# A change to a kernel

A Trainium2 kernel in Tile. Each change is traced through the code before it is run; then its result is given, and at the end why.

## The inputs

From the reference program:

~~~python
D_MODEL = 2048
BATCH = 1
SEQ = 512
DEPTH = 1
DEC_BATCH = 8
DEC_SEQ = 4
PAST_LEN = 2048
PAGE_SIZE = 128
GLA_WIDTH = D_MODEL // 2
N_GLA_HEADS = 4
GLA_DV = GLA_WIDTH // N_GLA_HEADS
GLA_DK = GLA_DV // 2
GLA_KEY_WIDTH = N_GLA_HEADS * GLA_DK
GLA_GATE_RANK = 16
GLA_GATE_NORM = 16.0
GLA_CHUNK = 16
ATT_WIDTH = D_MODEL - GLA_WIDTH
N_ATT_HEADS = 8
ATT_HEAD_DIM = ATT_WIDTH // N_ATT_HEADS
DILATED_CONFIGS = ((128, 1), (512, 4), (2048, 16))
MAX_WINDOW = 2048
SUB_WINDOW = 128
ATT_BLOCK = 128
D_FF = 4 * D_MODEL
RMS_EPS = 1e-6
IN_COLS = 2 * GLA_KEY_WIDTH + 2 * GLA_WIDTH + GLA_GATE_RANK + 3 * ATT_WIDTH
kernel_name = 'hymba_gla_dilated_alibi_decode_step'
_first_inputs = setup_inputs
_narrow_inputs = setup_inputs
~~~

The reference program's inputs, by name, type and shape:

~~~text
x_prompt: float32 [1, 512, 2048]
x_sample: float32 [8, 4, 2048]
cache_k_win: float32 [1, 8, 2048, 8, 128]
cache_v_win: float32 [1, 8, 2048, 8, 128]
state_gla: float32 [1, 8, 4, 128, 256]
attn_norm_w: float32 [1, 2048]
w_in: float32 [1, 2048, 6160]
w_gk_up: float32 [1, 16, 512]
b_gk: float32 [1, 512]
gla_norm_w: float32 [1, 256]
att_out_norm_w: float32 [1, 1024]
w_out: float32 [1, 2048, 2048]
ffn_norm_w: float32 [1, 2048]
w_up: float32 [1, 2048, 8192]
w_down: float32 [1, 8192, 2048]
final_norm_w: float32 [2048]
~~~

## The kernel

This version passes the check below. Parts that the changes do not touch are left out, as marked.

~~~python
from contextlib import ExitStack
import numpy as np
import concourse.bass as bass
import concourse.tile as tile
from concourse import mybir
F32 = mybir.dt.float32
R32 = mybir.dt.float32r
U8 = mybir.dt.uint8
AF = mybir.ActivationFunctionType
OP = mybir.AluOpType
AX = mybir.AxisListType
D = 2048
NTOK = 544
SEQ = 512
HALF = 272
EPS = 1e-6
QSCALE = 128.0 ** -0.5
SLOPES = [2.0 ** -(h + 1) for h in range(8)]
VE = 4
NCH = 32
NROW = 320
NKV = 3
NSLOT = 70
DEBUG = 0
PROG = [0]
SQP = 0
NSQ = 2
LNEXP = "natural_log_exp_and_others"
TH_R = 1500
BG2 = 1
SG_R = 2.0
SG_R2 = 1.5
SG_C = 60
NG_A = 1
NG_G = 2
POOL_M = 15
TH_G = 2000
TH_S = 1000
LAG = 10000
NG = 2
NS = 2
MARKS = None
NRAW = 3
NWH = 3
NSLOT2 = 7
POOL_SUB = 96
LEVELS = [64, 32, 16, 8, 4, 2, 1]
GQ, GK, GV, GG, GLR, AQ, AK, AV = 0, 512, 1024, 2048, 3072, 3088, 4112, 5136
def in_blocks():
    order = []
    for g in range(2):
        order += [("q", 4 * g + i, AQ + 128 * (4 * g + i)) for i in range(4)]
        for i in range(4):
            h = 4 * g + i
            order += [("k", h, AK + 128 * h), ("v", h, AV + 128 * h)]
    for h in range(4):
        order += [("gq", h, GQ + 128 * h), ("gk", h, GK + 128 * h)]
        order += [("gv", 2 * h + j, GV + 256 * h + 128 * j) for j in range(2)]
    order += [("gg", j, GG + 128 * j) for j in range(8)]
    return order
def width(ap):
    n = 1
    for x in ap.shape[1:]:
        n *= x
    return n
class Engine:
    def __init__(self, engine, key, clk):
        self.engine, self.key, self.clk = engine, key, clk
    def __getattr__(self, name):
        f = getattr(self.engine, name)
        def call(*a, **k):
            if self.key != "P":
                self.clk[self.key] = max(self.clk[self.key], self.clk["P"] - self.clk["lag"])
            self.clk[self.key] += self.cost(name, a, k)
            return f(*a, **k)
        return call
    def cost(self, name, a, k):
        n = width(a[1] if name == "tensor_reduce" else a[0])
        if self.key == "P":
            if name == "transpose":
                return 109
            if a[1].dtype == R32:
                return 116
            return 1.68 * n if n >= 128 else 426
        if self.key == "S":
            return 100 + 0.83 * n
        if self.key == "G":
            return 120 + 2.25 * n
        if name == "tensor_copy" or name == "memset":
            return 60 + 0.7 * n
        if name == "reciprocal":
            return 60 + 6.3 * n
        return 65 + 1.07 * n + (65 if k.get("accum_out") is not None else 0)
def body(nc, tc, A):
    with ExitStack() as ctx:
        _body(ctx, nc, tc, A)
def _body(ctx, nc, tc, A):
    pool = ctx.enter_context(tc.tile_pool(name="sb", bufs=1))
    psum = ctx.enter_context(tc.tile_pool(name="ps", bufs=1, space=bass.MemoryType.PSUM))
    ctx.enter_context(tc.manual_schedule())
    bank = [psum.tile([128, 512], F32, name=f"bank{i}") for i in range(8)]
    mbank = bank[:4]
    bfree = list(bank[4:])
    def balloc():
        return bfree.pop(0)
    def brel(*bs):
        bfree.extend(bs)
    kvctx = ExitStack()
    kvpool = kvctx.enter_context(tc.tile_pool(name="kv", bufs=NKV))
    nfree, nfree2 = [NSLOT], [0]
    cnt = [0]
    pool2 = []
    home = {}
    def alloc(dt=F32):
        cnt[0] += 1
        n = f"b{cnt[0]}"
        if nfree[0]:
            nfree[0] -= 1
            t = pool.tile([128, NTOK], dt, name=n, tag="blk", bufs=NSLOT)
            home[id(t)] = (t, nfree)
        elif nfree2[0]:
            nfree2[0] -= 1
            t = pool2[0].tile([128, NTOK], dt, name=n, tag="blk2", bufs=NSLOT2)
            home[id(t)] = (t, nfree2)
        else:
            raise SystemExit(f"no slots at {slot[0]}")
        return t
    def rel(*ts):
        for t in ts:
            home.pop(id(t))[1][0] += 1
    def room():
        return nfree[0] + nfree2[0]
    def kv_done():
        kvctx.close()
        pool2.append(ctx.enter_context(tc.tile_pool(name="sb2", bufs=NSLOT2)))
        nfree2[0] = NSLOT2
    vtok = pool.tile([128, 4, 256], F32, name="vtok")
    ktok = pool.tile([128, 4, 128], F32, name="ktok")
    AT = pool.tile([128, 4, 128], F32, name="AT")
    ST = pool.tile([128, 4, 256], F32, name="ST")
    cst = pool.tile([128, 546], F32, name="cst")
    ones = pool.tile([128, 128], F32, name="ones")
    msk = pool.tile([128, 8, 128], U8, name="msk")
    nw = pool.tile([128, 58], F32, name="nw")
    st = pool.tile([128, 64], F32, name="st")
    las = pool.tile([32, 128], F32, name="las")
    tas = pool.tile([32, 128], F32, name="tas")
    ktS = pool.tile([128, 4, 32], F32, name="ktS")
    dlS = pool.tile([128, 4, 8], F32, name="dlS")
    ident = cst[:, 0:128]
    tri = cst[:, 128:256]
    tri4 = cst[:32, 256:288]
    bmask = cst[:, 288:544].rearrange("p (b t) -> p b t", b=8)
    slope_c = cst[:, 544:546]
    clk = {"lag": 0.0, "V": 0.0, "S": 0.0, "G": 0.0, "P": 0.0}
    V, S, G, P = (Engine(e, k, clk) for e, k in ((nc.vector, "V"), (nc.scalar, "S"), (nc.gpsimd, "G"), (nc.tensor, "P")))
    W = []
    order = in_blocks()
    for i in range(len(order)):
        for hf in range(2):
            W.append(A["win"][i, hf])
    n_in = len(W)
    wo_seq = [(0, 0), (1, 0), (0, 1), (1, 1)]
    for nb in range(2, 16):
        wo_seq += [(nb, 0), (nb, 1)]
    for nb, hf in wo_seq:
        W.append(A["wout"][nb, hf])
    for g in range(8):
        for nb in range(8):
            for hf in range(2):
                W.append(A["wup"][g * 8 + nb, hf])
        for nb in range(32 if g == 7 else 16):
            W.append(A["wdn"][g, nb % 16])
    loaded = [0]
    def load():
        i = loaded[0]
        if i < len(W):
            raws[i] = pool.tile([128, 8, 128], F32, name=f"raw{i}", tag="raw", bufs=NRAW)
            nc.sync.dma_start(raws[i], W[i])
        loaded[0] += 1
    raws, whm, wlm = {}, {}, {}
    def split_q(i, q):
        h = whm[i, q] = pool.tile([128, 4, 128], R32, name=f"wh{i}_{q}", tag="wh", bufs=NWH)
        l = wlm[i, q] = pool.tile([128, 4, 128], R32, name=f"wl{i}_{q}", tag="wl", bufs=NWH)
        r = raws[i][:, 4 * q:4 * q + 4, :]
        clk["lag"] = 1e9
        S.activation(h, r, AF.Copy)
        (G if 4 <= i < POOL_SUB and POOL_M >> (i % 2 * 2 + q) & 1 else V).tensor_sub(l, r, h.bitcast(F32))
        clk["lag"] = 0.0
        spl[i, q] = clk["G" if 4 <= i < POOL_SUB and POOL_M >> (i % 2 * 2 + q) & 1 else "V"]
    def half(t, hf):
        return t[:, hf * HALF:(hf + 1) * HALF]
    def wops(i):
        return (lambda c: whm[i, c // 4][:, c % 4, :]), (lambda c: wlm[i, c // 4][:, c % 4, :])
    def mm(pb, w, x, start, stop, hs=(0, 1)):
        for hf in hs:
            r = P.matmul(pb[hf][:, :HALF], w, half(x, hf), start=start, stop=stop)
        if MARKS is not None:
            MARKS.append((slot[0], r.ins.name))
    spl = {}
    slot = [0]
    later = []
    gens = []
    sgens = []
    def defer(n, fn):
        later.append((slot[0] + n, fn))
    def begin():
        due = [f for s, f in later if s <= slot[0]]
        later[:] = [(s, f) for s, f in later if s > slot[0]]
        for f in due:
            f()
    def step(lst, k=0):
        while k < len(lst):
            g = lst[k]
            try:
                if next(g) != "wait":
                    return True
                k += 1
            except StopIteration:
                lst.remove(g)
        return False
    def backlog():
        return max(clk["V"], clk["S"]) - clk["P"]
    def bg(n=1):
        if DEBUG:
            print("slot", slot[0], "room", room(), "bl", int(backlog()), {k: int(v / 1e3) for k, v in clk.items()}, [g.__name__ for g in gens[:3]], len(sgens), PROG)
        while clk["V"] + 1000 < clk["P"] + TH_S and step(sgens):
            pass
        n = 0
        for g in list(gens):
            if n >= NG or backlog() > TH_G:
                break
            if rdy.get(id(g), 0) > clk["P"] + TH_R:
                continue
            try:
                if next(g) != "wait":
                    n += 1
                    rdy[id(g)] = max(clk[e] for e in "VSG")
            except StopIteration:
                gens.remove(g)
    rdy = {}
    mrot = [0]
    def mpair():
        i = mrot[0]
        mrot[0] ^= 1
        return mbank[2 * i], mbank[2 * i + 1]
    def put_x(dst_h, dst_l, src, scale=None):
        if scale is None:
            S.activation(dst_h, src, AF.Copy)
            V.tensor_sub(dst_l, src, dst_h.bitcast(F32))
        else:
            S.activation(dst_h, src, AF.Copy, scale=scale)
            V.scalar_tensor_tensor(dst_l, src, scale, dst_h.bitcast(F32), op0=OP.mult, op1=OP.subtract)
# ... lines 254 to 256 left out
    def xload(c):
        nc.sync.dma_start(xraw[c], A["xT"][c])
    wraw = {}
    def w0load(n, d):
        t = wraw[n, d] = alloc()
        nc.sync.dma_start(t[:, :512], A["win"][n, d // 2][:, (d % 2) * 512:(d % 2) * 512 + 512])
# ... lines 263 to 276 left out
    loaded[0] = 6
# ... lines 278 to 283 left out
    X = []
    sqt = [alloc() for _ in range(NSQ)]
    def xsplit(c):
        xh, xl = alloc(R32), alloc(R32)
        put_x(xh, xl, xraw[c], nw[:, c:c + 1])
        X.append((xh, xl))
    def xsquare(c):
        eng, acc = ((G, ssA), (V, ssB))[c % 2]
        sq = acc if c < 2 else sqt[c % NSQ]
        if SQP >> (c % 8) & 1:
            G.tensor_mul(sq, xraw[c], xraw[c])
        else:
            S.activation(sq, xraw[c], AF.Square)
        if c >= 2:
            eng.tensor_add(acc, acc, sq)
        rel(xraw[c])
    W0 = {}
    def w0split(n, d):
        h, l = W0[n, d] = alloc(R32), alloc(R32)
        r = wraw[n, d][:, :512]
        S.activation(h[:, :512], r, AF.Copy)
        V.tensor_sub(l[:, :512], r, h[:, :512].bitcast(F32))
        rel(wraw[n, d])
    B = {}
    r_bc = alloc()
    def rsq(dst, ps, n, t, y):
        S.activation(y, ps, AF.Ln, scale=1.0 / n, bias=st[:, 63:64])
        V.tensor_scalar(dst, ps, 1.0 / n, EPS, op0=OP.mult, op1=OP.add)
        S.activation(y, y, AF.Exp, scale=-0.5)
        V.tensor_mul(t, y, y)
        V.scalar_tensor_tensor(t, t, -0.5, dst, op0=OP.mult, op1=OP.mult)
        V.scalar_tensor_tensor(dst, t, 1.5, y, op0=OP.add, op1=OP.mult)
    def rms_r(dst, srcs, n, banks):
        t, y = alloc(), alloc()
        for hf in range(2):
            for i, s in enumerate(srcs):
                P.matmul(banks[hf][:, :HALF], ones, half(s, hf), start=i == 0, stop=i == len(srcs) - 1)
        for hf in range(2):
            rsq(half(dst, hf), banks[hf][:, :HALF], n, half(t, hf), half(y, hf))
        rel(t, y)
    KVS = {g: alloc() for g in range(2)}
    ready = {}
    def evac_in(idx, pb):
        kind, h, _ = order[idx]
        t = alloc()
        sc = QSCALE if kind in ("q", "gq") else 1.0
        for hf in range(2):
# ... lines 331 to 339 left out
    def is_ready(*keys):
        return all(k in ready and ready[k] < slot[0] for k in keys)
    AO = {}
    att_done = []
    tabs = {}
    def make_tab(h):
        tabs[h] = t = alloc()
        G.tensor_scalar(t[:, :512], Dt[:, :512], SLOPES[h], None, op0=OP.mult)
        G.tensor_add(t[:, :512], t[:, :512], Ct[:, :512])
    def att_prompt(h):
# ... lines 350 to 359 left out
        def scores(tb, b, off):
            W_ = (tb + 1) * 128
            P.matmul(b[:, off:off + W_], q[:, tb * 128:(tb + 1) * 128], k[:, :W_], start=True, stop=True)
        def zmax(tb, b, off):
            W_ = (tb + 1) * 128
            p = pt[tb] = alloc()
            V.tensor_tensor_reduce(p[:, :W_], b[:, off:off + W_], tab[:, 512 - W_:512], 1.0, -3e38, OP.add, OP.max,
                                   st[:, tb:tb + 1])
            V.tensor_scalar(st[:, 8 + tb:9 + tb], st[:, tb:tb + 1], -1.0, None, op0=OP.mult)
            S.activation(p[:, :W_], p[:, :W_], AF.Exp, bias=st[:, 8 + tb:9 + tb], accum_out=st[:, 4 + tb:5 + tb])
        def norm(tb):
            W_ = (tb + 1) * 128
            p = pt[tb]
            V.reciprocal(st[:, 12 + tb:13 + tb], st[:, 4 + tb:5 + tb])
            S.activation(p[:, :W_], p[:, :W_], AF.Copy, scale=st[:, 12 + tb:13 + tb])
        pT = {}
        def trans(tb, b, off):
            for sb in range(tb + 1):
                P.transpose(b[:, off + sb * 128:off + (sb + 1) * 128], pt[tb][:, sb * 128:(sb + 1) * 128], ident)
        while len(bfree) < 2:
            yield "wait"
        b0, b1 = balloc(), balloc()
# ... lines 382 to 393 left out
        b0, b1 = balloc(), balloc()
# ... lines 395 to 405 left out
        b0, b1 = balloc(), balloc()
# ... lines 407 to 416 left out
        b0, b1 = balloc(), balloc()
# ... lines 418 to 426 left out
        b0 = balloc()
        for tb in range(4):
# ... lines 429 to 440 left out
    def kvload(ap):
        kvn[0] += 1
        t = kvpool.tile([128, VE * NROW], F32, name=f"kv{kvn[0]}", tag="kv")
        nc.sync.dma_start(t, ap)
        return t
    def att_sample():
# ... lines 447 to 450 left out
        def prefetch():
            if seq:
                pend.append(kvload(seq.pop(0)))
        for _ in range(NKV - 1):
            prefetch()
        def dot(i0, i1, acc):
            PROG[0] += 1
            V.scalar_tensor_tensor(i0, i0, 1.0, i1, op0=OP.mult, op1=OP.mult, accum_out=acc)
# ... lines 459 to 542 left out
    Y = [None] * 16
# ... lines 544 to 558 left out
        b0, b1 = balloc(), balloc()
# ... lines 560 to 576 left out
    GO = {}
    GW = {}
    turn = [0]
    def gla(h):
# ... lines 581 to 595 left out
        S.activation(tas, tas, AF.Exp, scale=-1.0)
        S.activation(t[:, :512], t[:, :512], AF.Ln, bias=1.0)
        S.activation(tas, tas, AF.Ln, bias=1.0)
# ... lines 599 to 630 left out
        E = {}
        def lev_a(i):
            w = LEVELS[i]
            e = E[i] = alloc()
            ev = e[:, :SEQ].rearrange("p (n u w) -> p n u w", u=2, w=w)
            bw = bb[:, :SEQ].rearrange("p (n u w) -> p n u w", u=2, w=w)
            ref = bw[:, :, 0, w - 1:w].to_broadcast([128, SEQ // (2 * w), w])
            V.tensor_sub(ev[:, :, 1, :], bw[:, :, 1, :], ref)
            V.tensor_sub(ev[:, :, 0, :], ref, bw[:, :, 0, :])
            S.activation(e[:, :SEQ], e[:, :SEQ], AF.Exp)
        def lev_b(i):
            w = LEVELS[i]
            ev = E[i][:, :SEQ].rearrange("p (n u w) -> p n u w", u=2, w=w)
            for u, s in ((1, q), (0, k)):
                sv = s[:, :SEQ].rearrange("p (n u w) -> p n u w", u=2, w=w)
                V.tensor_mul(ev[:, :, u, :], ev[:, :, u, :], sv[:, :, u, :])
# ... lines 647 to 718 left out
        b0 = balloc()
# ... lines 720 to 723 left out
        s0 = [alloc() for _ in range(4)]
# ... lines 725 to 743 left out
        b0, b1, b2 = balloc(), balloc(), balloc()
# ... lines 745 to 763 left out
        vs = s0[0][:, 256:512]
# ... lines 765 to 772 left out
        b0 = balloc()
# ... lines 774 to 813 left out
        b0, b1 = balloc(), balloc()
# ... lines 815 to 837 left out
    def xmm(n, c):
        h, l = (w[:, c % 4 * 128:c % 4 * 128 + 128] for w in W0[n, c // 4])
        xh, xl = X[c]
        mm(pp[n], h, xh, c == 0, False)
        mm(pp[n], h, xl, False, False)
        mm(pp[n], l, xh, False, c == 15)
    b0, b1 = balloc(), balloc()
    for c in range(14):
        if c + 2 < 16:
            xsplit(c + 2)
        if c % 4 < 3 and c < 12:
            w0split(c % 4, c // 4 + 1)
        if c > 2:
            xsquare(c - 3)
        if c == 6:
            nc.sync.dma_start(Dt[:, :512], A["dc"][0])
            nc.sync.dma_start(Ct[:, :512], A["dc"][1])
            nc.sync.dma_start(Ds[:, :324], A["dcs"][0])
            nc.sync.dma_start(Cs[:, :324], A["dcs"][1])
        if c == 13:
            for k in range(c - 2, 16):
                xsquare(k)
            load()
        for n in range(3):
            xmm(n, c)
        if c % 4 == 3:
            for n in range(3):
                rel(*W0[n, c // 4])
    for n in range(3):
        xmm(n, 14)
        xmm(n, 15)
        if n == 0:
            split_q(6, 0)
            split_q(6, 1)
            rms_r(r_bc, [ssA, ssB], D, (b0, b1))
            rel(ssA, ssB, *sqt)
    brel(*pp[2])
    for n in range(3):
        evac_in(n, pp[n])
        rel(*W0[n, 3])
    slot[0] = 6
    mt = [alloc(), alloc()]
    for i in range(2):
        nc.sync.dma_start(mt[i][:, :512].rearrange("p (a b) -> p a b", a=4), A["msk"][:, 4 * i:4 * i + 4, :])
    def mask_cast():
        for i in range(2):
            V.tensor_copy(msk[:, 4 * i:4 * i + 4, :], mt[i][:, :512].rearrange("p (a b) -> p a b", a=4))
        rel(*mt)
    defer(2, mask_cast)
    sgens.append(att_sample())
    for h in range(8):
        gens.append(att_prompt(h))
    for h in range(4):
        gens.append(gla(h))
    gens.append(att_norm())
    def glr_block():
        tl = GW["a"] = alloc()
        GW["w"] = alloc()
        t2 = alloc(R32)
        nc.sync.dma_start(GW["w"][:33, :512], A["wgk"])
        rawg = tl[:, :256]
        hl = t2[:, :512].rearrange("p (c n) -> p c n", n=32)
        nc.sync.dma_start(rawg, A["wglr"])
        rg = rawg.rearrange("p (c n) -> p c n", n=16)
        S.activation(hl[:, :, 0:16], rg, AF.Copy)
        V.tensor_sub(hl[:, :, 16:32], rg, hl[:, :, 0:16].bitcast(F32))
        return tl, t2, hl
    def slot_main(i, pb, xs_, c0, first, last, evac=None, nbg=1, hs=(0, 1)):
        begin()
        while loaded[0] < i + NRAW:
            load()
        if (i, 0) not in whm:
            split_q(i, 0)
            split_q(i, 1)
        nx = i + 1 < len(W)
        if nx:
            split_q(i + 1, 0)
        h, l = wops(i)
        for q in range(2):
            clk["P"] = max(clk["P"], spl[i, q])
            for c in range(4 * q, 4 * q + 4):
                xh, xl = xs_[c0 + c]
                mm(pb, h(c), xh, first and c == 0, False, hs)
                mm(pb, h(c), xl, False, False, hs)
            if q or BG2:
                bg(nbg)
            for c in range(4 * q, 4 * q + 4):
                mm(pb, l(c), xs_[c0 + c][0], False, last and c == 7, hs)
            if q == 0 and nx:
                split_q(i + 1, 1)
        if evac is not None:
            evac(pb)
        slot[0] += 1
    att_tail = []
    for idx in range(3, len(order)):
        kind, h, _ = order[idx]
        if idx == 22:
            gl = glr_block()
        if kind == "gq" and h == 0:
            begin()
            pb = mpair()
            for c in range(16):
                for p in range(2):
                    for hf in range(2):
                        P.matmul(pb[hf][:32, :HALF], gl[2][:, c, :], half(X[c][p], hf),
                                 start=c == 0 and p == 0, stop=c == 15 and p == 1)
            glra = GW["a"]
            for hf in range(2):
                V.tensor_mul(half(glra, hf)[:32], pb[hf][:32, :HALF], half(r_bc, hf)[:32])
            V.memset(glra[32:33], 1.0)
            ready["glr"] = slot[0]
            rel(gl[1])
        pb = (b0, b1) if idx == 3 else mpair()
        slot_main(2 * idx, pb, X, 0, True, False)
        if idx == len(order) - 1:
            for c in range(8):
                rel(*X[c])
            fin_att = True
        slot_main(2 * idx + 1, pb, X, 8, False, True, evac=lambda pb, idx=idx: evac_in(idx, pb))
        if idx == 3:
            brel(b0, b1)
    for c in range(8, 16):
        rel(*X[c])
    rel(r_bc)
    def drain(cond, lst):
        n = 0
        while not cond():
            slot[0] += 1
            begin()
            clk["P"] = max(clk["P"], clk["V"], clk["S"])
            bg(2)
            n += 1
            assert n < 1000
        if DEBUG:
            print("drained", n)
    drain(lambda: att_fin[0], gens)
    def put_go(n):
        a, b = alloc(R32), alloc(R32)
        put_x(a, b, GO[n])
        rel(GO[n])
        Y[8 + n] = (a, b)
    X2 = [None] * 16
    xr = {}
    def xr_load(nb):
        if nb < 16:
            xr[nb] = alloc()
            nc.sync.dma_start(xr[nb], A["xT"][nb])
    ss2 = alloc()
    r2 = alloc()
    def evac_wo(nb):
        def f(pb):
            t = xr[nb]
            for hf in range(2):
                V.tensor_add(half(t, hf), pb[hf][:, :HALF], half(t, hf))
            a, b = alloc(R32), alloc(R32)
            put_x(a, b, t, nw[:, 16 + nb:17 + nb])
            X2[nb] = (a, b)
            if nb == 0:
                S.activation(ss2, t, AF.Square)
            else:
                q = alloc()
                S.activation(q, t, AF.Square)
                G.tensor_add(ss2, ss2, q)
                rel(q)
            def st_():
                nc.sync.dma_start(A["x2s"][nb], t)
                rel(t)
            defer(1, st_)
        return f
    xr_load(0)
    xr_load(1)
    wpb = {}
    base = n_in
    for s, (nb, hf) in enumerate(wo_seq):
        if hf == 0:
            wpb[nb] = mpair()
        if hf == 1 and nb == 0:
            drain(lambda: all(n in GO for n in range(8)), gens)
            for n in range(8):
                put_go(n)
        slot_main(base + s, wpb[nb], Y, 8 * hf, hf == 0, hf == 1, evac=evac_wo(nb) if hf else None, nbg=2)
        if hf == 1:
            xr_load(nb + 2)
        elif nb == 0:
            pass
    for a, b in Y:
        rel(a, b)
    base += len(wo_seq)
    begin()
    slot[0] += 1
    begin()
    acc = [alloc() for _ in range(16)]
    rel(GW["a"], GW["w"])
    def state_upd():
        kv = [0]
        for h in range(4):
            for b in range(8):
                sv, vb = sub[kv[0] % len(sub)]
                kv[0] += 1
                nc.sync.dma_start(sv, A["s0"][h][:, b * 256:(b + 1) * 256])
                nc.sync.dma_start(vb, A["vs"][h][4 * b:4 * b + 4, :].rearrange("t v -> (t v)")[None, :].to_broadcast([128, 1024]))
                yield
                V.tensor_scalar(sv, sv, dlS[:, h, b:b + 1], None, op0=OP.mult)
                for i in range(4):
                    V.scalar_tensor_tensor(sv, vb[:, i * 256:(i + 1) * 256], ktS[:, h, 4 * b + i:4 * b + i + 1], sv,
                                           op0=OP.mult, op1=OP.add)
                yield
                yield
                nc.sync.dma_start(A["gs"][h][:, b * 256:(b + 1) * 256], sv)
                yield
    sub = [(vtok.rearrange("p a b -> p (a b)")[:, i * 256:(i + 1) * 256], t.rearrange("p a b -> p (a b)"))
           for i, t in enumerate([ST])]
    su = state_upd()
    def x2load(nb):
        nc.sync.dma_start(acc[nb], A["x2s"][nb])
    for n in range(16):
        defer(4 + n // 2, lambda n=n: x2load(n))
    defer(13, lambda: gens.append(su))
    ah = [None] * 8
    b0, b1 = balloc(), balloc()
    r2done = [False]
    def evac_up(n):
        def f(pb):
            if not r2done[0]:
                rms_r(r2, [ss2], D, (b0, b1))
                rel(ss2)
                r2done[0] = True
            t = alloc()
            for hf in range(2):
                V.scalar_tensor_tensor(half(t, hf), pb[hf][:, :HALF], 0.0, half(r2, hf), op0=OP.max, op1=OP.mult)
            S.activation(t, t, AF.Square)
            ah[n] = (alloc(R32), alloc(R32))
            put_x(ah[n][0], ah[n][1], t)
            rel(t)
        return f
    ss3 = [alloc(), alloc()]
    sq3 = [alloc(), alloc()]
    def evac_dn(g, nb):
        def f(pb):
            for hf in range(2):
                V.tensor_add(half(acc[nb], hf), pb[hf][:, :HALF], half(acc[nb], hf))
        return f
    def evac_last(hf, nb):
        def f(pb):
            t = half(acc[nb], hf)
            V.tensor_add(t, pb[hf][:, :HALF], t)
            if nb:
                square(hf, nb - 1)
            if nb == 15:
                square(hf, nb)
        return f
    def square(hf, nb):
        t = half(acc[nb], hf)
        eng, a, q = ((V, ss3[0], sq3[0]), (G, ss3[1], sq3[1]))[nb % 2]
        a, q = half(a, hf), half(q, hf)
        if nb < 2:
            S.activation(a, t, AF.Square)
        else:
            S.activation(q, t, AF.Square)
            if nb < 15:
                eng.tensor_add(a, a, q)
        S.activation(t, t, AF.Copy, scale=nw[:, 32 + nb:33 + nb])
    r3, tt, yy = r2, alloc(), alloc()
    def final_r(hf):
        pb = (b0, b1)[hf][:, :HALF]
        for i, a in enumerate((ss3[0], ss3[1], sq3[1])):
            P.matmul(pb, ones, half(a, hf), start=i == 0, stop=i == 2)
        rsq(half(r3, hf), pb, D, half(tt, hf), half(yy, hf))
    def final_out(hf, nb):
        t = half(acc[nb], hf)
        V.tensor_mul(t, t, half(r3, hf))
        if hf:
            out_dma(hf, nb)
        else:
            defer(1, lambda: out_dma(hf, nb))
    def out_dma(hf, nb):
        (nc.scalar if hf and nb % 2 else nc.sync).dma_start(half(A["yT"][nb], hf), half(acc[nb], hf))
    for g in range(8):
        for n in range(8):
            pb = mpair()
            slot_main(base, pb, X2, 0, True, False)
            slot_main(base + 1, pb, X2, 8, False, True, evac=evac_up(n))
            base += 2
        if g < 7:
            for nb in range(16):
                slot_main(base, mpair(), ah, 0, True, True, evac=evac_dn(g, nb))
                base += 1
            for n in range(8):
                rel(*ah[n])
    for hf in range(2):
        for nb in range(16):
            slot_main(base, mpair(), ah, 0, True, True, evac=evac_last(hf, nb), hs=(hf,))
            base += 1
        if hf == 0:
            defer(1, lambda: final_r(0))
            for nb in range(16):
                defer(3 + nb // 2, lambda nb=nb: final_out(0, nb))
    drain(lambda: not gens and not sgens, gens)
    final_r(1)
    for nb in range(16):
        final_out(1, nb)
    assert base == len(W) and not later
def shape_consts():
    f = np.float32
    cst = np.zeros((128, 546), f)
    cst[:, :128] = np.eye(128)
    s = np.arange(128)
    cst[:, 128:256] = (s[:, None] <= s[None, :]) / 16.0
    t = np.arange(32)
    cst[:32, 256:288] = ((t[:, None] // 4 == t[None, :] // 4) & (t[:, None] <= t[None, :])) / 16.0
    bm = (np.arange(8)[:, None] == t[None, :] // 4)
    cst[:, 288:544] = bm.reshape(1, 256)
    for g in range(2):
        cst[:, 544 + g] = [SLOPES[4 * g + p // 32] for p in range(128)]
    msk = np.zeros((128, 8, 128), f)
    a, b = s[:, None], s[None, :]
    for i, w in enumerate(LEVELS):
        msk[:, i] = (a // (2 * w) == b // (2 * w)) & (a % (2 * w) < w) & (b % (2 * w) >= w)
    msk[:, 7] = np.eye(128)
    def mult(d):
        return ((d >= 0) & (d <= 128)).astype(f) + ((d >= 0) & (d % 4 == 0) & (d <= 512)) + \
            ((d >= 0) & (d % 16 == 0) & (d <= 2048))
    d = np.arange(128)[:, None] + 384 - np.arange(512)[None, :]
    c = mult(d).astype(f)
    dc = np.stack([np.where(c > 0, -d, -1e30), np.log(np.maximum(c, 1))]).astype(f)
    i = np.arange(128) % 4
    dist = sample_dist(i)
    c = mult(dist).astype(f)
    dcs = np.stack([np.where(c > 0, -dist, -1e30), np.log(np.maximum(c, 1))]).astype(f)
    return cst, msk, dc, dcs
def sample_dist(i):
    i = np.asarray(i)[:, None]
    j = np.arange(33, 129)[None, :]
    rec = np.arange(1920, 2048)[None, :]
    new = np.arange(4)[None, :]
    return np.concatenate([16 * j + 0 * i, 4 * j + 0 * i, 2048 + i - rec, i - new], 1)
def prep(x_prompt, x_sample, cache_k_win, cache_v_win, state_gla, attn_norm_w, w_in, w_gk_up, b_gk,
         gla_norm_w, att_out_norm_w, w_out, ffn_norm_w, w_up, w_down, final_norm_w):
    ca = np.ascontiguousarray
    m = {}
    x = np.concatenate([x_prompt[0], x_sample.reshape(32, D)], 0)
    m["xT"] = ca(x.T).reshape(16, 128, NTOK)
    w = w_in[0]
    cols = np.concatenate([np.arange(c, c + 128) for _, _, c in in_blocks()])
    nb = len(in_blocks())
    m["win"] = ca(w[:, cols].reshape(2, 8, 128, nb, 128).transpose(3, 0, 2, 1, 4)).reshape(nb, 2, 128, 1024)
    m["wglr"] = ca(w[:, GLR:GLR + 16].reshape(16, 128, 16).transpose(1, 0, 2)).reshape(128, 256)
    wo = w_out[0].reshape(2, 8, 128, 16, 128).transpose(3, 0, 2, 1, 4)[:, ::-1]
    m["wout"] = ca(wo).reshape(16, 2, 128, 1024)
    m["wup"] = ca(w_up[0].reshape(2, 8, 128, 64, 128).transpose(3, 0, 2, 1, 4)).reshape(64, 2, 128, 1024)
    m["wdn"] = ca(w_down[0].reshape(8, 8, 128, 16, 128).transpose(0, 3, 2, 1, 4)).reshape(8, 16, 128, 1024)
    def col(v):
        return v.reshape(-1, 128).T
    m["nw"] = ca(np.concatenate([col(attn_norm_w[0]), col(ffn_norm_w[0]), col(final_norm_w),
                                 col(att_out_norm_w[0]), col(gla_norm_w[0])], 1))
    m["wgk"] = ca(np.concatenate([w_gk_up[0], w_gk_up[0], b_gk], 0))
    i = np.arange(4)
    idx = np.concatenate([2048 + i[:, None] - 16 * np.arange(33, 129)[None],
                          2048 + i[:, None] - 4 * np.arange(33, 129)[None],
                          0 * i[:, None] + np.arange(1920, 2048)[None]], 1)
    kg = cache_k_win[0][:, idx]
    kg = kg.transpose(3, 0, 1, 4, 2).reshape(2, 128, NCH, VE * NROW)
    m["kcg"] = ca(kg.transpose(0, 2, 1, 3))
    vg = cache_v_win[0][:, idx]
    vg = vg.transpose(3, 0, 1, 4, 2).reshape(2, 128, NCH, VE * NROW)
    m["vcg"] = ca(vg.transpose(0, 2, 1, 3))
    m["s0"] = ca(state_gla[0].transpose(1, 2, 0, 3)).reshape(4, 128, 2048)
    m["cst"], m["msk"], m["dc"], m["dcs"] = shape_consts()
    return m
OUTS = {"yT": (16, 128, NTOK), "kT": (8, 128, NTOK), "vT": (8, 128, NTOK), "gp": (4, 128, 256), "gs": (4, 128, 2048)}
SCRATCH = {"x2s": (16, 128, NTOK), "vs": (4, 32, 256)}
def program(arrays):
    import concourse.bacc as _bacc
    nc = _bacc.Bacc("TRN2", target_bir_lowering=False, num_devices=1)
    A = {}
    for n, a in arrays.items():
        A[n] = nc.dram_tensor(n, a.shape, mybir.dt.from_np(a.dtype), kind="ExternalInput").ap()
    for n, s in OUTS.items():
        A[n] = nc.dram_tensor(n, s, F32, kind="ExternalOutput").ap()
    for n, s in SCRATCH.items():
        A[n] = nc.dram_tensor(n, s, F32, kind="Internal").ap()
    with tile.TileContext(nc) as tc:
        body(nc, tc, A)
    return nc
def finish(r):
    y = r["yT"].reshape(D, NTOK).T
    k = r["kT"].transpose(2, 0, 1)
    v = r["vT"].transpose(2, 0, 1)
    gs = r["gs"].reshape(4, 128, 8, 256).transpose(2, 0, 1, 3)
    ca = np.ascontiguousarray
    return (ca(y[:SEQ])[None], ca(y[SEQ:]).reshape(8, 4, D), ca(k[:SEQ])[None, None], ca(v[:SEQ])[None, None],
            ca(r["gp"])[None, None], ca(k[SEQ:]).reshape(1, 8, 4, 8, 128), ca(v[SEQ:]).reshape(1, 8, 4, 8, 128),
            ca(gs)[None])
def kernel(**inputs):
    from concourse.bass_utils import run_bass_kernel_spmd as _run
    arrays = prep(**{n: np.asarray(a) for n, a in inputs.items()})
    nc = program(arrays)
    r = _run(nc, [arrays], core_ids=[0])
    return finish(r.results[0])
~~~

## The check

Each version is built for the chip and then run in the instruction-level simulator with its race detector on. The run must end, and the outputs must be finite and agree with the reference within bounds. A version can fail by a data race, a semaphore race, a deadlock, NaN or inf, wrong values, a read of memory that it has not written, or a refusal by the build. The simulator fills memory that was never written with NaN and refuses most reads of bytes that still belong to an earlier tile. Tile gives a tile its slot at its first write; tiles of one tag take their slots in the order in which the code first writes them, while other ready work may be reordered; a deadlock over slots is found when the kernel is built. The race detector takes semaphore waits and drains, with what follows from them, as order. Queue order serves between TensorE's matmuls and transposes, except in the row-tile case below; on another engine it does not order a compute instruction's write after an earlier compute instruction's read, whatever the distance. It also counts as data races, when nothing orders them, two engines on one PSUM bank and 32-partition quadrant, reads included; two matmuls from different row tiles of one tiling mode into one bank and quadrant; and two Pool instructions in which different Q7 cores both read or both write the same 16 partitions, the cores being counted from each operand's start partition. A wait on an engine's compute instruction covers its earlier compute instructions. Most reads of SBUF or PSUM bytes last written under another tensor's name are refused, padding included.

## Change 1, to the kernel above

~~~diff
--- before.py
+++ after.py
@@ -43,6 +43,11 @@
 NRAW = 3
 NWH = 3
 NSLOT2 = 7
+NSLOT3 = 9
+SUMS = 5
+SUD = 1
+NUB = 4
+UD = 2
 POOL_SUB = 96
 LEVELS = [64, 32, 16, 8, 4, 2, 1]
 GQ, GK, GV, GG, GLR, AQ, AK, AV = 0, 512, 1024, 2048, 3072, 3088, 4112, 5136
@@ -96,6 +101,8 @@
         _body(ctx, nc, tc, A)
 def _body(ctx, nc, tc, A):
     pool = ctx.enter_context(tc.tile_pool(name="sb", bufs=1))
+    fixctx = ExitStack()
+    fix = fixctx.enter_context(tc.tile_pool(name="fix", bufs=1, side="right"))
     psum = ctx.enter_context(tc.tile_pool(name="ps", bufs=1, space=bass.MemoryType.PSUM))
     ctx.enter_context(tc.manual_schedule())
     bank = [psum.tile([128, 512], F32, name=f"bank{i}") for i in range(8)]
@@ -107,46 +114,43 @@
         bfree.extend(bs)
     kvctx = ExitStack()
     kvpool = kvctx.enter_context(tc.tile_pool(name="kv", bufs=NKV))
-    nfree, nfree2 = [NSLOT], [0]
+    tiers = [([NSLOT], pool, "blk", NSLOT)]
     cnt = [0]
-    pool2 = []
     home = {}
     def alloc(dt=F32):
         cnt[0] += 1
         n = f"b{cnt[0]}"
-        if nfree[0]:
-            nfree[0] -= 1
-            t = pool.tile([128, NTOK], dt, name=n, tag="blk", bufs=NSLOT)
-            home[id(t)] = (t, nfree)
-        elif nfree2[0]:
-            nfree2[0] -= 1
-            t = pool2[0].tile([128, NTOK], dt, name=n, tag="blk2", bufs=NSLOT2)
-            home[id(t)] = (t, nfree2)
-        else:
-            raise SystemExit(f"no slots at {slot[0]}")
-        return t
+        for free, p, tag, bufs in tiers:
+            if free[0]:
+                free[0] -= 1
+                t = p.tile([128, NTOK], dt, name=n, tag=tag, bufs=bufs)
+                home[id(t)] = (t, free)
+                return t
+        raise SystemExit(f"no slots at {slot[0]}")
     def rel(*ts):
         for t in ts:
             home.pop(id(t))[1][0] += 1
     def room():
-        return nfree[0] + nfree2[0]
+        return sum(t[0][0] for t in tiers)
     def kv_done():
         kvctx.close()
-        pool2.append(ctx.enter_context(tc.tile_pool(name="sb2", bufs=NSLOT2)))
-        nfree2[0] = NSLOT2
-    vtok = pool.tile([128, 4, 256], F32, name="vtok")
-    ktok = pool.tile([128, 4, 128], F32, name="ktok")
-    AT = pool.tile([128, 4, 128], F32, name="AT")
-    ST = pool.tile([128, 4, 256], F32, name="ST")
-    cst = pool.tile([128, 546], F32, name="cst")
+        tiers.append(([NSLOT2], ctx.enter_context(tc.tile_pool(name="sb2", bufs=NSLOT2)), "blk2", NSLOT2))
+    def fix_done():
+        fixctx.close()
+        tiers.append(([NSLOT3], ctx.enter_context(tc.tile_pool(name="sb3", bufs=NSLOT3, side="right")), "blk3", NSLOT3))
+    vtok = fix.tile([128, 4, 256], F32, name="vtok")
+    ktok = fix.tile([128, 4, 128], F32, name="ktok")
+    AT = fix.tile([128, 4, 128], F32, name="AT")
+    ST = fix.tile([128, 4, 256], F32, name="ST")
+    cst = fix.tile([128, 546], F32, name="cst")
     ones = pool.tile([128, 128], F32, name="ones")
-    msk = pool.tile([128, 8, 128], U8, name="msk")
+    msk = fix.tile([128, 8, 128], U8, name="msk")
     nw = pool.tile([128, 58], F32, name="nw")
     st = pool.tile([128, 64], F32, name="st")
-    las = pool.tile([32, 128], F32, name="las")
-    tas = pool.tile([32, 128], F32, name="tas")
-    ktS = pool.tile([128, 4, 32], F32, name="ktS")
-    dlS = pool.tile([128, 4, 8], F32, name="dlS")
+    las = fix.tile([32, 128], F32, name="las")
+    tas = fix.tile([32, 128], F32, name="tas")
+    ktS = fix.tile([128, 4, 32], F32, name="ktS")
+    dlS = fix.tile([128, 4, 8], F32, name="dlS")
     ident = cst[:, 0:128]
     tri = cst[:, 128:256]
     tri4 = cst[:32, 256:288]
@@ -165,12 +169,20 @@
         wo_seq += [(nb, 0), (nb, 1)]
     for nb, hf in wo_seq:
         W.append(A["wout"][nb, hf])
+    def up_blocks(g):
+        return [(g, n) for n in range(g > 0, 8)] + ([(g + 1, 0)] if g < 7 else [])
+    paired = set()
     for g in range(8):
-        for nb in range(8):
-            for hf in range(2):
-                W.append(A["wup"][g * 8 + nb, hf])
-        for nb in range(32 if g == 7 else 16):
-            W.append(A["wdn"][g, nb % 16])
+        for g2, n in up_blocks(g):
+            W += [A["wup"][g2 * 8 + n, hf] for hf in range(2)]
+        if g < 7:
+            paired.update(range(len(W), len(W) + 16, 2))
+        W += [A["wdn"][g, nb % 16] for nb in range(32 if g == 7 else 16)]
+    preps, uidx, pdone = [], {}, [0]
+    def prep_to(n):
+        while pdone[0] < min(n, len(preps)):
+            preps[pdone[0]]()
+            pdone[0] += 1
     loaded = [0]
     def load():
         i = loaded[0]
@@ -179,15 +191,55 @@
             nc.sync.dma_start(raws[i], W[i])
         loaded[0] += 1
     raws, whm, wlm = {}, {}, {}
-    def split_q(i, q):
-        h = whm[i, q] = pool.tile([128, 4, 128], R32, name=f"wh{i}_{q}", tag="wh", bufs=NWH)
-        l = wlm[i, q] = pool.tile([128, 4, 128], R32, name=f"wl{i}_{q}", tag="wl", bufs=NWH)
-        r = raws[i][:, 4 * q:4 * q + 4, :]
+    def split_w(key, r, eng):
+        h = whm[key] = pool.tile([128, 4, 128], R32, name="wh%d_%d" % key, tag="wh", bufs=NWH)
+        l = wlm[key] = pool.tile([128, 4, 128], R32, name="wl%d_%d" % key, tag="wl", bufs=NWH)
         clk["lag"] = 1e9
         S.activation(h, r, AF.Copy)
-        (G if 4 <= i < POOL_SUB and POOL_M >> (i % 2 * 2 + q) & 1 else V).tensor_sub(l, r, h.bitcast(F32))
+        eng.tensor_sub(l, r, h.bitcast(F32))
         clk["lag"] = 0.0
-        spl[i, q] = clk["G" if 4 <= i < POOL_SUB and POOL_M >> (i % 2 * 2 + q) & 1 else "V"]
+        spl[key] = clk[eng.key]
+    def split_q(i, q):
+        split_w((i, q), raws[i][:, 4 * q:4 * q + 4, :], G if 4 <= i < POOL_SUB and POOL_M >> (i % 2 * 2 + q) & 1 else V)
+    def sum_tile():
+        t = alloc()
+        return t, t[:, :512].rearrange("p (c n) -> p c n", c=4)
+    def pair_preps(i):
+        v = {}
+        def a(r, q):
+            return raws[i + r][:, 4 * q:4 * q + 4, :]
+        def sm(k, x, y, op):
+            t, v[k] = sum_tile()
+            (G if SUMS >> (k - 1) & 1 else V).tensor_tensor(v[k], x, y, op=op)
+            v[-k] = t
+        def take(u, k):
+            split_w((i, u), v[k], V)
+            rel(v[-k])
+        def u0():
+            split_w((i, 0), a(0, 0), V)
+            sm(1, a(1, 0), a(1, 1), OP.add)
+            sm(2, v[1], a(0, 0), OP.subtract)
+        def u1():
+            split_w((i, 1), a(0, 1), V)
+            sm(4, a(0, 1), v[2], OP.subtract)
+            sm(3, a(0, 0), a(1, 0), OP.subtract)
+            load_to(i + NRAW + 1)
+        def u6():
+            split_w((i, 6), a(1, 1), V)
+            load_to(i + NRAW + 2)
+        return [u0, u1, lambda: take(2, 4), lambda: take(3, 1), lambda: take(4, 3), lambda: take(5, 2), u6]
+    def load_to(n):
+        while loaded[0] < n:
+            load()
+    i = 6
+    while i < len(W):
+        uidx[i] = len(preps)
+        if i in paired:
+            preps += pair_preps(i)
+            i += 2
+        else:
+            preps += [lambda i=i: split_q(i, 0), lambda i=i: split_q(i, 1)]
+            i += 1
     def half(t, hf):
         return t[:, hf * HALF:(hf + 1) * HALF]
     def wops(i):
@@ -198,6 +250,7 @@
         if MARKS is not None:
             MARKS.append((slot[0], r.ins.name))
     spl = {}
+    post = []
     slot = [0]
     later = []
     gens = []
@@ -867,8 +920,7 @@
         xmm(n, 14)
         xmm(n, 15)
         if n == 0:
-            split_q(6, 0)
-            split_q(6, 1)
+            prep_to(2)
             rms_r(r_bc, [ssA, ssB], D, (b0, b1))
             rel(ssA, ssB, *sqt)
     brel(*pp[2])
@@ -904,14 +956,8 @@
         return tl, t2, hl
     def slot_main(i, pb, xs_, c0, first, last, evac=None, nbg=1, hs=(0, 1)):
         begin()
-        while loaded[0] < i + NRAW:
-            load()
-        if (i, 0) not in whm:
-            split_q(i, 0)
-            split_q(i, 1)
-        nx = i + 1 < len(W)
-        if nx:
-            split_q(i + 1, 0)
+        load_to(i + NRAW)
+        prep_to(uidx[i] + 3)
         h, l = wops(i)
         for q in range(2):
             clk["P"] = max(clk["P"], spl[i, q])
@@ -919,12 +965,14 @@
                 xh, xl = xs_[c0 + c]
                 mm(pb, h(c), xh, first and c == 0, False, hs)
                 mm(pb, h(c), xl, False, False, hs)
+            if post:
+                post.pop(0)()
             if q or BG2:
                 bg(nbg)
             for c in range(4 * q, 4 * q + 4):
                 mm(pb, l(c), xs_[c0 + c][0], False, last and c == 7, hs)
-            if q == 0 and nx:
-                split_q(i + 1, 1)
+            if q == 0:
+                prep_to(uidx[i] + 4)
         if evac is not None:
             evac(pb)
         slot[0] += 1
@@ -1004,6 +1052,32 @@
                 rel(t)
             defer(1, st_)
         return f
+    def state_upd(h, b, sv, vbs):
+        def fetch():
+            nc.sync.dma_start(sv, A["s0"][h][:, b * 256:(b + 1) * 256])
+            for i, vb in enumerate(vbs):
+                r = slice(4 * b + 2 * i, 4 * b + 2 * i + 2)
+                nc.sync.dma_start(vb, A["vs"][h][r, :].rearrange("t v -> (t v)")[None, :].to_broadcast([128, 512]))
+        def update():
+            V.tensor_scalar(sv, sv, dlS[:, h, b:b + 1], None, op0=OP.mult)
+            for i in range(4):
+                V.scalar_tensor_tensor(sv, vbs[i // 2][:, i % 2 * 256:i % 2 * 256 + 256],
+                                       ktS[:, h, 4 * b + i:4 * b + i + 1], sv, op0=OP.mult, op1=OP.add)
+        return fetch, update, lambda: nc.sync.dma_start(A["gs"][h][:, b * 256:(b + 1) * 256], sv)
+    def flat(t):
+        return t.rearrange("p a b -> p (a b)")
+    def start_upd():
+        bufs = [(flat(vtok)[:, :256], (flat(ST)[:, :512], flat(ST)[:, 512:])),
+                (flat(vtok)[:, 256:512], (flat(AT), flat(ktok)))]
+        own = [alloc() for _ in range(3 * (NUB - 2))]
+        for i in range(0, len(own), 3):
+            bufs.append((own[i][:, :256], (own[i + 1][:, :512], own[i + 2][:, :512])))
+        for k in range(32):
+            fetch, update, put = state_upd(k // 8, k % 8, *bufs[k % NUB])
+            defer(k, fetch)
+            defer(k + UD, update)
+            defer(k + NUB - 1, put)
+        defer(31 + NUB, lambda: (rel(*own), fix_done()))
     xr_load(0)
     xr_load(1)
     wpb = {}
@@ -1015,6 +1089,7 @@
             drain(lambda: all(n in GO for n in range(8)), gens)
             for n in range(8):
                 put_go(n)
+            defer(SUD, start_upd)
         slot_main(base + s, wpb[nb], Y, 8 * hf, hf == 0, hf == 1, evac=evac_wo(nb) if hf else None, nbg=2)
         if hf == 1:
             xr_load(nb + 2)
@@ -1028,55 +1103,101 @@
     begin()
     acc = [alloc() for _ in range(16)]
     rel(GW["a"], GW["w"])
-    def state_upd():
-        kv = [0]
-        for h in range(4):
-            for b in range(8):
-                sv, vb = sub[kv[0] % len(sub)]
-                kv[0] += 1
-                nc.sync.dma_start(sv, A["s0"][h][:, b * 256:(b + 1) * 256])
-                nc.sync.dma_start(vb, A["vs"][h][4 * b:4 * b + 4, :].rearrange("t v -> (t v)")[None, :].to_broadcast([128, 1024]))
-                yield
-                V.tensor_scalar(sv, sv, dlS[:, h, b:b + 1], None, op0=OP.mult)
-                for i in range(4):
-                    V.scalar_tensor_tensor(sv, vb[:, i * 256:(i + 1) * 256], ktS[:, h, 4 * b + i:4 * b + i + 1], sv,
-                                           op0=OP.mult, op1=OP.add)
-                yield
-                yield
-                nc.sync.dma_start(A["gs"][h][:, b * 256:(b + 1) * 256], sv)
-                yield
-    sub = [(vtok.rearrange("p a b -> p (a b)")[:, i * 256:(i + 1) * 256], t.rearrange("p a b -> p (a b)"))
-           for i, t in enumerate([ST])]
-    su = state_upd()
     def x2load(nb):
         nc.sync.dma_start(acc[nb], A["x2s"][nb])
     for n in range(16):
         defer(4 + n // 2, lambda n=n: x2load(n))
-    defer(13, lambda: gens.append(su))
-    ah = [None] * 8
     b0, b1 = balloc(), balloc()
     r2done = [False]
-    def evac_up(n):
+    ah = [None] * 8
+    perm = (0, 2, 4, 6, 1, 3, 5, 7)
+    prev = {}
+    held = []
+    xop = {k: [None] * 4 for k in ("B11", "B21", "B22", "T1", "T2", "T3", "T4")}
+    def new_x():
+        t = alloc(R32), alloc(R32)
+        held.extend(t)
+        return t
+    def parts(names, j, src):
+        t = new_x()
+        put_x(t[0], t[1], src)
+        for hf, k in enumerate(names):
+            xop[k][j] = (half(t[0], hf), half(t[1], hf))
+    def first_op(j):
+        a = prev["a"]
+        if j % 2 == 0:
+            prev["b"] = new_x()
+        h, l = (half(t, j % 2) for t in prev["b"])
+        xop["B11"][j] = (h, l)
+        post.append(lambda: put_x(h, l, half(a, 0)))
+    def xops(n, a):
+        j = n // 2
+        if n % 2 == 0:
+            prev["a"] = a
+            if n:
+                first_op(j)
+            return
+        a1, a2 = prev["a"], a
+        def mix():
+            ta = alloc()
+            V.tensor_sub(half(ta, 0), half(a1, 1), half(a1, 0))
+            V.tensor_sub(half(ta, 1), half(a2, 1), half(a1, 1))
+            rel(a1)
+            tb = alloc()
+            V.tensor_sub(half(tb, 0), half(a2, 1), half(ta, 0))
+            V.tensor_sub(half(tb, 1), half(a2, 0), half(tb, 0))
+            rel(a2)
+            post.insert(0, lambda: (parts(("T2", "T4"), j, tb), rel(tb)))
+            post.insert(0, lambda: (parts(("T1", "T3"), j, ta), rel(ta)))
+        post.append(lambda: parts(("B21", "B22"), j, a2))
+        post.append(mix)
+    def split_a(n, t):
+        ah[n] = (alloc(R32), alloc(R32))
+        put_x(ah[n][0], ah[n][1], t)
+        rel(t)
+    def evac_up(g, n):
         def f(pb):
             if not r2done[0]:
                 rms_r(r2, [ss2], D, (b0, b1))
                 rel(ss2)
+                brel(b0, b1)
                 r2done[0] = True
             t = alloc()
             for hf in range(2):
                 V.scalar_tensor_tensor(half(t, hf), pb[hf][:, :HALF], 0.0, half(r2, hf), op0=OP.max, op1=OP.mult)
             S.activation(t, t, AF.Square)
-            ah[n] = (alloc(R32), alloc(R32))
-            put_x(ah[n][0], ah[n][1], t)
-            rel(t)
+            if g < 7 or n == 0:
+                xops(n, t)
+            else:
+                split_a(n, t)
         return f
-    ss3 = [alloc(), alloc()]
-    sq3 = [alloc(), alloc()]
-    def evac_dn(g, nb):
-        def f(pb):
-            for hf in range(2):
-                V.tensor_add(half(acc[nb], hf), pb[hf][:, :HALF], half(acc[nb], hf))
-        return f
+    STEPS = (("B11", ((0, 0, 1), (1, 1, 1))), ("B21", ((0, 0, 1),)), ("B22", ((0, 1, 1),)),
+             ("T1", ((1, 1, 1), (1, 0, 0))), ("T3", ((1, 1, 1), (0, 1, 0))), ("T2", ((1, 1, 1),)), ("T4", ((1, 0, 1),)))
+    def down_pair(i, p):
+        for u, (x, outs) in enumerate(STEPS):
+            if u % 3 == 0:
+                begin()
+            prep_to(uidx[i] + u + 3)
+            if post:
+                post.pop(0)()
+            clk["P"] = max(clk["P"], spl[i, u])
+            b = bq.pop(0)
+            ps = b[:, :HALF]
+            for n, (k, c) in enumerate((k, c) for k in range(3) for c in range(4)):
+                w, o = ((whm, 0), (wlm, 0), (whm, 1))[k]
+                r = P.matmul(ps, w[i, u][:, c, :], xop[x][c][o], start=n == 0, stop=n == 11)
+                if MARKS is not None:
+                    MARKS.append((slot[0], r.ins.name))
+            for d, t, plus in outs:
+                y = half(acc[2 * p + d], t)
+                (V.tensor_add if plus else V.tensor_sub)(y, y, ps)
+            bq.append(b)
+        slot[0] += 1
+    def to_diff(p, op):
+        z = half(acc[2 * p + 1], 1)
+        for y in (half(acc[2 * p], 1), half(acc[2 * p + 1], 0)):
+            G.tensor_tensor(y, y, z, op=op)
+    bq = list(mbank) + [bank[4], bank[5], bank[6], bank[7]]
     def evac_last(hf, nb):
         def f(pb):
             t = half(acc[nb], hf)
@@ -1097,7 +1218,7 @@
             if nb < 15:
                 eng.tensor_add(a, a, q)
         S.activation(t, t, AF.Copy, scale=nw[:, 32 + nb:33 + nb])
-    r3, tt, yy = r2, alloc(), alloc()
+    r3 = r2
     def final_r(hf):
         pb = (b0, b1)[hf][:, :HALF]
         for i, a in enumerate((ss3[0], ss3[1], sq3[1])):
@@ -1113,26 +1234,42 @@
     def out_dma(hf, nb):
         (nc.scalar if hf and nb % 2 else nc.sync).dma_start(half(A["yT"][nb], hf), half(acc[nb], hf))
     for g in range(8):
-        for n in range(8):
-            pb = mpair()
+        for g2, n in up_blocks(g):
+            pb = bq.pop(0), bq.pop(0)
             slot_main(base, pb, X2, 0, True, False)
-            slot_main(base + 1, pb, X2, 8, False, True, evac=evac_up(n))
+            slot_main(base + 1, pb, X2, 8, False, True, evac=evac_up(g2, n))
+            bq.extend(pb)
+            if g == g2 == 0 and n == 0:
+                first_op(0)
             base += 2
+            if g in (0, 7) and n > 1:
+                for p in (n - 2,) if n < 7 else (5, 6, 7):
+                    to_diff(p, OP.add if g else OP.subtract)
         if g < 7:
-            for nb in range(16):
-                slot_main(base, mpair(), ah, 0, True, True, evac=evac_dn(g, nb))
-                base += 1
-            for n in range(8):
-                rel(*ah[n])
+            for p in range(8):
+                down_pair(base, p)
+                base += 2
+            assert not post
+            rel(*held)
+            held.clear()
+            if g < 6:
+                first_op(0)
+            else:
+                split_a(0, prev["a"])
+    b0, b1 = bq.pop(0), bq.pop(0)
+    ss3, sq3 = [alloc(), alloc()], [alloc(), alloc()]
+    tt, yy = alloc(), alloc()
+    ah = [ah[n] for n in perm]
     for hf in range(2):
         for nb in range(16):
-            slot_main(base, mpair(), ah, 0, True, True, evac=evac_last(hf, nb), hs=(hf,))
+            pb = {hf: bq.pop(0)}
+            slot_main(base, pb, ah, 0, True, True, evac=evac_last(hf, nb), hs=(hf,))
+            bq.append(pb[hf])
             base += 1
         if hf == 0:
             defer(1, lambda: final_r(0))
             for nb in range(16):
                 defer(3 + nb // 2, lambda nb=nb: final_out(0, nb))
-    drain(lambda: not gens and not sgens, gens)
     final_r(1)
     for nb in range(16):
         final_out(1, nb)
@@ -1185,7 +1322,8 @@
     wo = w_out[0].reshape(2, 8, 128, 16, 128).transpose(3, 0, 2, 1, 4)[:, ::-1]
     m["wout"] = ca(wo).reshape(16, 2, 128, 1024)
     m["wup"] = ca(w_up[0].reshape(2, 8, 128, 64, 128).transpose(3, 0, 2, 1, 4)).reshape(64, 2, 128, 1024)
-    m["wdn"] = ca(w_down[0].reshape(8, 8, 128, 16, 128).transpose(0, 3, 2, 1, 4)).reshape(8, 16, 128, 1024)
+    wd = w_down[0].reshape(8, 4, 2, 128, 16, 128).transpose(0, 4, 3, 2, 1, 5)
+    m["wdn"] = ca(wd).reshape(8, 16, 128, 1024)
     def col(v):
         return v.reshape(-1, 128).T
     m["nw"] = ca(np.concatenate([col(attn_norm_w[0]), col(ffn_norm_w[0]), col(final_norm_w),
~~~

### Trace

1. Hunks, in order.
 - Constants `NSLOT3=9`, `SUMS=5`, `NUB=4`, `UD=2`, `SUD=1`.
 - Pool `fix` (`side="right"`) takes vtok, ktok, AT, ST, cst, msk, las, tas, ktS, dlS.
 - `alloc` walks `tiers`; `fix_done` closes `fix` and opens `sb3` (tag blk3).
 - W is reordered through `up_blocks`; `paired` marks wdn pairs.
 - A list `preps` of split units replaces calls of `split_q`; `pair_preps` gives seven units per pair.
 - `slot_main` uses `load_to`, `prep_to` and `post`.
 - `state_upd` moves to the wout phase with deferred fetch, update and put.
 - The FFN gets `xops`, `parts`, `first_op`, `down_pair`, `to_diff` and the bank ring `bq`. The final drain goes.
 - `prep` regroups the w_down rows by parity.

2. SBUF space. Known left side: 70×2176 = 152320; raw 12288; wh and wl 12288; ones 512, nw 232, st 256: 177896. The sb2 pool is 15232 (kv 15360). The fix tiles sum to 4096+2048+2048+4096+2184+1024+512+512+512+128 = 17160, and sb3 is 19584. With kv and fix: 210416. With sb2 and sb3: 212712, or 212736 if nw rounds up to 256. The Trainium skill puts about 208 KiB (212992) as usable. It fits, by only about 100 bytes of about 212,800, if the left-out lines (254 to 283) add no `pool.tile`. This margin is thin but not a failure on the printed lines.

3. Weight order. `n_in` is 96 and wout takes 32, so base starts at 128. Group 0 has 9 up blocks (n=0..7 and (1,0)), 18 entries, so its first pair is 146, the value of `len(W)` when `paired` is filled. Later groups take n=1..7 plus the next group's 0; group 7 takes 1..7. The run loop uses the same `up_blocks`, and `uidx` exists for every even pair base. Consistent.

4. Do raw buffers (3) survive a pair? At slot i−1, `load_to(i+2)` brings in i and i+1; i+1 reuses the buffer of i−2, already split. `u0` reads both. `u1` ends the reads of raw i with `sm(3, a(0, 0), a(1, 0), ...)`, and only then `load_to(i + NRAW + 1)` loads i+2 and i+3, the latter over raw i. Raw i+1 is last read in `u6`, which then loads i+4. The next pair's `u0` comes at step 5 and finds i+2 and i+3 loaded. After the last pair, entries up to i+4 are loaded, and the next slot's `load_to(i+5)` adds none.

5. wh/wl with three buffers. In `down_pair`, `prep_to(uidx[i] + u + 3)` holds units u, u+1, u+2; u+2 reuses u−1, whose matmuls are already issued. In `slot_main`, the +4 comes after all matmuls of q=0. At the end of a pair the limit is uidx+9, two units of the next item. No unit is overwritten before its reads are emitted, so there is no slot cycle.

6. Is the algebra right? a(r,q) is output block r, row parity q; the new w_down layout gives row n=2j+s at index (s,j), as needed. Sums: v1=A21+A22, v2=v1−A11, v4=A12−v2, v3=A11−A21. Moving side: T1=B12−B11, T3=B22−B12, T2=B22−T1, T4=B21−T2. C22 collects A11·B11, v1·T1, v3·T3, v2·T2, which is Winograd's C22. Block (0,1) collects v4·B22 − v3·T3, which equals C12−C22. Block (1,0) collects A22·T4 − v1·T1; with this sign of T4 it equals C21−C22. C11 is A11·B11+A12·B21. `to_diff` subtracts z at the start and adds it in group 7, so x2 is kept right.

7. Are acc tiles loaded before `to_diff`? FFN starts at relative slot 33; `x2load(n)` is due at 37+n//2. After n=2 (slots 37, 38), p=0 needs acc 0 and 1, loaded at 37. After n=6, p=4 needs 8 and 9, due at 41. After n=7 (slot 48), p=5..7 needs up to 15, due at 44. x2s block 15 is stored at slot 32 by `begin()`. In order.

8. The `post` queue. Four pops per block. After n=1: `parts`, `mix`; `mix` inserts ta's and tb's parts at the front, so four entries are consumed in n=2's block. n=2 adds one, popped in n=3. Last: n=7's four go during (g+1,0), whose evac adds none, so `assert not post` holds and every xop entry is written before `down_pair`. `first_op(0)` after the downs is popped in n=1, before `mix` releases a1. In group 6, `split_a(0, prev["a"])` takes the tile of (7,0), and `perm` orders ah to match the layout.

9. Slot counts. End of wout: Y 32, X2 32, ss2, r2, GW 2, own 6, xr 1, q 1 = 76 of 77. Whether KVS and tables are released lies in left-out lines (partly att_sample). FFN: X2 32, acc 16, r2 = 49; held is 4+24 = 28; next a 1; sums at most 4: 82 of 86. `fix_done` falls at slot 38, while held is still small. Final phase: 49+16+6 plus temporaries. It holds.

10. State update. For buffer k%4: fetch at D+k (k=0 runs at the next begin), update D+k+2, put D+k+3, refill D+k+4. In one begin the list order puts lower k first. The last put is D+34 and `fix_done` is D+35, so ktS and dlS live long enough. AT and ktok are 512 wide, matching 2×256 rows. Does a gla tail still use vtok, ST, AT or ktok after GO is set, or does ident? `drain(lambda: all(n in GO ...))` precedes it; the tail, lines 815 to 837, is left out. Tile orders the accesses emitted either way.

11. PSUM. `bq` holds all eight banks, b0 and b1 among them; they serve `rms_r` in the first evac and Tile tracks the tiles. Each down group is 12 matmuls with one start in its own bank, 272 fp32 columns, so no second group clears its bits. `V.tensor_add(y, y, ps)` has one PSUM input; Pool operands in `sm` and `to_diff` are SBUF only. The final b0, b1 are popped from `bq`, leaving six. Legal.

12. Removed final drain: state updates no longer live in `gens`, and deferred `final_out(0, ...)` ends at slot 10 of the 16 that follow. `assert ... not later` is met. Two SBUF inputs all start at partition 0.

13. No fault was found. The riskiest access is raw i+3 over raw i, closed by `load_to(i + NRAW + 1)` coming after `sm(3, ...)`. What stays open is the thin space margin, the one-slot margin at wout's end, and the gla tail. The forecast is a pass.

Verdict before the run: it passes the check (chance of passing: 80 in 100).

### Result

The version passed the check.

## Why change 1 passed

A near version read memory that it had not written, or went out of bounds:

~~~text
RuntimeError: Attempt to read data for sbuf tensor b415_10849 (id: 1177) accessed memory that's potentially conflicting with
  - b321_8209 (line 123, 
~~~

From that version to this one (the hunks that bear on the fault; 11 others are left out):

~~~diff
--- before.py
+++ after.py
@@ -1215,15 +1235,14 @@
         (nc.scalar if hf and nb % 2 else nc.sync).dma_start(half(A["yT"][nb], hf), half(acc[nb], hf))
     for g in range(8):
-        for n in range(8):
+        for g2, n in up_blocks(g):
             pb = bq.pop(0), bq.pop(0)
             slot_main(base, pb, X2, 0, True, False)
-            slot_main(base + 1, pb, X2, 8, False, True, evac=evac_up(g, n))
+            slot_main(base + 1, pb, X2, 8, False, True, evac=evac_up(g2, n))
             bq.extend(pb)
-            if g == 0 and n == 4:
-                drain(lambda: not gens and not sgens, gens)
-                fix_done()
+            if g == g2 == 0 and n == 0:
+                first_op(0)
             base += 2
-            if g in (0, 7) and n > 0:
-                for p in (n - 1,) if n < 7 else (6, 7):
+            if g in (0, 7) and n > 1:
+                for p in (n - 2,) if n < 7 else (5, 6, 7):
                     to_diff(p, OP.add if g else OP.subtract)
         if g < 7:
~~~

The tight place is the first `to_diff`, which reads and writes `acc` tiles that only a deferred `x2load` fills. Tile n is due 4 + n // 2 slots after the `defer` calls. Each up block takes two slots, and in `slot_main` `begin()` runs only at a slot's start. Counting from the first up block as slot 0, n=2 covers slots 4 and 5, so `acc[0]` and `acc[1]`, due at 4, are loaded when `if g in (0, 7) and n > 1:` lets p=0 through. In general p = n - 2 is due at n + 2, and block n has begun slot 2n + 1.

The near version had `n > 0` and `(n - 1,)`. After n=1 only slots 0 to 3 had begun, while p=0 needed the load of slot 4. `G.tensor_tensor(y, y, z, op=op)` then read two tiles never written under their own names. The message fits: b415 is likely one of these `acc` tiles and b321 likely an earlier holder of the slot, though the message gives only their running numbers. The deciding rule, that most reads of bytes last written under another tensor's name are refused, comes from the check; the slot counts come from the code. On a chip (not run) the late load would also overwrite the subtraction.

The trace in hindsight. The forecast was right. Step 7 decided it: its counts (first up block at 33, `acc` 0 and 1 loaded at 37, n=2 at 37 and 38, the last load at 44) all recount correctly. Step 13 ranked the raw-buffer reuse as riskiest, but the tighter place was step 7, where p=0 has one slot to spare.

One small slip: step 4 says `load_to(i+2)` "brings in i and i+1", but i was already loaded at slot i−2, so only i+1 is new. Its conclusion stands.

Steps 2, 9 and 10 rested partly on left-out lines (extra `pool.tile` calls, release of KVS, the gla tail). The pass settles the space and slot doubts, since the kernel was built, and the tail doubt for the simulator only.

To carry over. When a deferred load feeds an in-place update whose loop position moves, compare the slot in which the load falls due with the last slot already begun at the first trip, not only at the later ones.
